# A change to a kernel

A Trainium2 kernel in raw Bass. Each change is traced through the code before it is run; then its result is given, and at the end why.

## The inputs

From the reference program:

~~~python
D_MODEL = 2048
BATCH = 1
SEQ = 256
DEPTH = 1
MLA_HEADS = 16
MLA_QK_DIM = 128
MLA_V_DIM = 128
MLA_Q_RANK = 512
MLA_KV_RANK = 256
IDX_HEADS = 16
IDX_DIM = 64
IDX_TOPK_MAX = 256
Q_BLOCK = 128
GLA_HEADS = 4
GLA_KEY_DIM = D_MODEL // 2
GLA_VAL_DIM = D_MODEL
GLA_GATE_RANK = 16
GLA_GATE_TAU = 16.0
GLA_CHUNK = 64
FFN_HIDDEN = -(-8 * D_MODEL // (3 * 256)) * 256
N_MIXERS = 2
DEEPNORM_ALPHA = (2 * DEPTH) ** 0.25
DEEPNORM_BETA = (8 * DEPTH) ** -0.25
NORM_EPS = 1e-5
kernel_name = "hybrid_dsa_gla_deepnorm"
_drawn_inputs = setup_inputs
def setup_inputs(seed: int = 0) -> dict:
    key = jax.random.key(seed)
    ks = iter(jax.random.split(key, 64))
    def nrm(shape, scale):
        return jax.random.normal(next(ks), shape, jnp.float32) * scale
    def gain(n):
        return 1.0 + nrm((n,), 0.02)
    D, F = D_MODEL, FFN_HIDDEN
    beta = DEEPNORM_BETA
    inp = {"x": nrm((BATCH, SEQ, D), 1.0)}
    inp["l0_w_in"] = nrm((D, MLA_Q_RANK + MLA_KV_RANK + IDX_DIM + IDX_HEADS), D ** -0.5)
    inp["l0_q_norm"] = gain(MLA_Q_RANK)
    inp["l0_kv_norm"] = gain(MLA_KV_RANK)
    inp["l0_w_uq"] = nrm((MLA_Q_RANK, MLA_HEADS * MLA_QK_DIM), MLA_Q_RANK ** -0.5)
    inp["l0_w_qidx"] = nrm((MLA_Q_RANK, IDX_HEADS * IDX_DIM), MLA_Q_RANK ** -0.5)
    inp["l0_w_uk"] = nrm((MLA_HEADS, MLA_QK_DIM, MLA_KV_RANK), MLA_KV_RANK ** -0.5)
    inp["l0_w_uv"] = nrm((MLA_HEADS, MLA_KV_RANK, MLA_V_DIM), MLA_KV_RANK ** -0.5)
    inp["l0_w_out"] = nrm((MLA_HEADS * MLA_V_DIM, D), beta * (MLA_HEADS * MLA_V_DIM) ** -0.5)
    inp["l0_ln1_g"] = gain(D)
    inp["l0_ln1_b"] = nrm((D,), 0.02)
    inp["l0_ffn_gate"] = nrm((D, F), D ** -0.5)
    inp["l0_ffn_up"] = nrm((D, F), D ** -0.5)
    inp["l0_ffn_down"] = nrm((F, D), beta * F ** -0.5)
    inp["l0_ln2_g"] = gain(D)
    inp["l0_ln2_b"] = nrm((D,), 0.02)
    inp["l1_w_in"] = nrm((D, 2 * GLA_KEY_DIM + 2 * GLA_VAL_DIM + GLA_GATE_RANK), D ** -0.5)
    inp["l1_w_gk_up"] = nrm((GLA_GATE_RANK, GLA_KEY_DIM), GLA_GATE_RANK ** -0.5)
    inp["l1_b_gk"] = nrm((GLA_KEY_DIM,), 0.1)
    inp["l1_head_norm"] = gain(GLA_VAL_DIM // GLA_HEADS)
    inp["l1_w_out"] = nrm((GLA_VAL_DIM, D), beta * GLA_VAL_DIM ** -0.5)
    inp["l1_ln1_g"] = gain(D)
    inp["l1_ln1_b"] = nrm((D,), 0.02)
    inp["l1_ffn_gate"] = nrm((D, F), D ** -0.5)
    inp["l1_ffn_up"] = nrm((D, F), D ** -0.5)
    inp["l1_ffn_down"] = nrm((F, D), beta * F ** -0.5)
    inp["l1_ln2_g"] = gain(D)
    inp["l1_ln2_b"] = nrm((D,), 0.02)
    return inp
def setup_inputs(seed=0):
    import zlib
    import numpy as np
    out = dict(_drawn_inputs(seed))
    spreads = {}
    factors = {'l0_q_norm': 5.219,
     'l0_kv_norm': 8.0,
     'l0_ln1_g': 2.674,
     'l0_ln1_b': 2.734,
     'l0_ln2_g': 2.791,
     'l0_ln2_b': 2.75}
    for name, (base, spread) in spreads.items():
        noise = np.random.default_rng([zlib.crc32(name.encode()), seed]).standard_normal(out[name].shape)
        drawn = base * np.exp(spread * noise) if base else spread * noise
        out[name] = __import__('jax').numpy.asarray(drawn.astype(out[name].dtype))
    for name, factor in factors.items():
        out[name] = (out[name] * factor).astype(out[name].dtype)
    return out
~~~

## The kernel

This version passes the check below. Parts that the changes do not touch are left out, as marked.

~~~python
from contextlib import ExitStack
import numpy as np
import concourse.bass as bass
from concourse import mybir
F32 = mybir.dt.float32
F32R = mybir.dt.float32r
ACT = mybir.ActivationFunctionType
ALU = mybir.AluOpType
AX = mybir.AxisListType
P = 128
D = 2048
S = 256
TOK = S // P
KD = D // P
Q_RANK = 512
KV_RANK = 256
IDX_DIM = 64
IDX_HEADS = 16
HEADS = 16
HD = 128
TOPK = min(256, S // 4)
FFN = 5632
KF = FFN // P
ALPHA = 2.0 ** 0.25
EPS = 1e-5
ATTN_SCALE = HD ** -0.5
IDX_SCALE = (IDX_HEADS ** -0.5) * (IDX_DIM ** -0.5)
W_IN = Q_RANK + KV_RANK + IDX_DIM + IDX_HEADS
KQ = Q_RANK // P
KV = KV_RANK // P
GH = 4
GROUPS = HEADS // GH
KEYS = S + P
MASKED = 1e30
NOT_CAUSAL = -3.0e38
TAKEN = -3.4e38
NOT_TAKEN = -3.2e38
RAW_ELEMS = 2048
HALF = RAW_ELEMS // 2
RING = 4
IN_COLS = S + W_IN
IN_SLOTS = 7
IN_RING = 3
IN_HELD = 6
IN_CUT = S + Q_RANK
IN_EARLY = 2
HIGH_FIRST = 4
IN_SPLITS = KD + HIGH_FIRST
WARM = 4
TURN_AT = 2
TURN_OUT = (4, 5, 6, 7)
R_QIDX = IN_SPLITS // 2
R_GROUP = 12
R_OUT = R_GROUP + 2 * GROUPS
R_FFN = R_OUT + KD
R_DOWN = R_FFN + 2 * KF
POOL_NORM = HEADS - GH
EARLY = 6
TILE_AFTER = (6, 10)
PIECE_OF = {s: s + EARLY for s in range(4 * GROUPS - EARLY)}
MORE = range(2 * R_GROUP + 4, 2 * R_GROUP + 8)
SPLIT_OF = {s: 2 * R_GROUP + 10 + s for s in range(10)}
SPLIT_OF.update({13: 2 * R_OUT + 4, 15: 2 * R_OUT + 5, 17: 2 * R_OUT + 6, 18: 2 * R_OUT + 7})
RELU = 3
CHUNKS = D // 512
LAST_PARTS = ((0, 0, 512), (1, 0, 512), (2, 0, 256), (2, 256, 512))
GC = 512
COL_GROUPS = D // GC
OUT_K = HALF // GC
OUT_HALVES = KD // OUT_K
M_PIECE = (1, 1, 2, 2)
M_PER_GROUP = sum(M_PIECE)
M_GROUP = 4
M_OUT = M_GROUP + GROUPS * M_PER_GROUP
M_DOWN = M_OUT + COL_GROUPS
def first_bank(s):
    g, j = divmod(s, 4)
    return M_GROUP + M_PER_GROUP * g + sum(M_PIECE[:j])
FC = 2 * P
TILES = FFN // FC
TILE_HALVES = KD // 2
GU_EARLY = 5
T1_CHUNKS = (2, 3, 0, 1)
T1_HALVES = (4, 5, 6, 7, 0, 1, 2, 3)
USED_FFN = KD - 1 + (OUT_HALVES - 1) * COL_GROUPS
USED_DOWN = USED_FFN + 3 + (TILE_HALVES - 1) * (TILES - 1)
PAIRS = TILES // 2
BLOCKS = 3
PAIR_K = 2 * BLOCKS
PLAIN = (KD - PAIR_K) // 2
PLAIN_SLOTS = 4
P1, P5, P6, P7, P2, P3, P4 = range(7)
def ffn_sequence():
    steps = []
    for p in range(1, PAIRS):
        for product, end in zip((P1, P5, P6, P7), range(1, PLAIN)):
            steps += [(p, "two", product), (p, "third", product), (p - 1, "second", end)]
        steps += [(p, part, product) for product in (P2, P3) for part in ("two", "third")]
        steps += [(p, "first", 0), (p, "two", P4), (p, "third", P4)]
        steps += [(p, "first", n) for n in range(1, PLAIN)] + [(p, "second", 0)]
    steps += [(PAIRS - 1, "second", n) for n in range(1, PLAIN)]
    return tuple(steps)
FFN_STEPS = ffn_sequence()
HID_AT = 2
BLOCK_MOVES = 16 * 16
V_FFN = 2 * R_FFN
HALVES_1 = TILE_HALVES - PLAIN + 1
V_PAIRS = V_FFN + TILE_HALVES + HALVES_1
V_DOWN = V_PAIRS + len(FFN_STEPS)
V_OF = {step: V_PAIRS + n for n, step in enumerate(FFN_STEPS)}
FFN_ENDS = tuple(sorted([V_OF[p, "second", PLAIN - 1] for p in range(PAIRS)]
                        + [V_OF[p, "first", PLAIN - 1] for p in range(1, PAIRS)]))
USED_PAIRS = USED_FFN + 3 + HALVES_1
Q_FACTOR = ("a11", "s1", "s2", "s3", "a12", "s4", "a22")
DOWN_QUADS = (0, 2, 4, 6, 8, 10, 12)
DOWN_PAIRS = 2
B11, B21, B12, B22 = range(4)
S3, S2, S4 = range(3)
T1, T3, T2, T4 = range(4)
Q_BLOCK = (B11, B21, B11, B22, B12, B11, B21)
Q_SUM = {2: T1, 4: T3, 5: T2, 6: T4}
PRODUCTS = 7
FOLDS = 8
REST = ((18, 19), (20, 21)), ((14, 15), (16, 17), (18, 19), (20, 21))
def down_plan():
    slots, units = [], []
    def slot(pair, kind, tiles):
        slots.append((pair, kind, tiles))
        return len(slots) - 1
    for pair in range(DOWN_PAIRS):
        between = [1, 3, 5, 7, 9, 11, 13]
        if pair == 0:
            first = [(tile, slot(pair, "both", (tile,))) for tile in between[:4]]
            between = between[4:] + [14, 15, 16, 17]
            for tiles in (first[:2], first[2:3], first[3:]):
                for col in range(2):
                    units += [(pair, b, 2 * col, 2, ("plain", tile, col)) for tile, b in tiles]
        steps = []
        for q, (tile, other) in enumerate(zip(DOWN_QUADS, between)):
            b, c = slot(pair, "both", (tile,)), slot(pair, "both", (other,))
            product = [(pair, b, Q_BLOCK[n], 1, ("product", q, n)) for n in range(PRODUCTS)]
            halves = [(pair, c, 2 * col, 2, ("plain", other, col)) for col in range(2)]
            cut = 2 - q % 2
            steps += product[:cut] + halves[:1] + product[cut:cut + 4] + halves[1:] + product[cut + 4:]
        units += steps
        for col in range(2):
            for tiles in REST[pair]:
                b = slot(pair, f"n{col + 1}", tiles)
                units += [(pair, b, 2 * n, 2, ("plain", tile, col)) for n, tile in enumerate(tiles)]
    return slots, units
DOWN_SLOTS, DOWN_UNITS = down_plan()
RING_BLOCKS = 2 * RING
LAST_LATE = RING
LAST_TURN = 5
LAST_HID = 13
def ring_places():
    widths = [1 if kind == "third" else 2 for _, kind, _ in FFN_STEPS]
    widths += [unit[3] for unit in DOWN_UNITS[:len(DOWN_UNITS) - LAST_LATE]]
    at, places, before = 0, {}, {}
    held = {x: V_PAIRS - RING + x // 2 for x in range(RING_BLOCKS)}
    for v, width in enumerate(widths, V_PAIRS):
        if at + width > RING_BLOCKS:
            at = 0
        places[v], before[v] = at, max(held[x] for x in range(at, at + width))
        held.update((x, v) for x in range(at, at + width))
        at = (at + width) % RING_BLOCKS
    return places, before
PLACES, BEFORE = ring_places()
FREED = {v: min(w for w in BEFORE if BEFORE[w] >= v) for v in range(V_PAIRS, V_DOWN)}
SLOT_FIRST = tuple(min(u for u, unit in enumerate(DOWN_UNITS) if unit[1] == b) for b in range(len(DOWN_SLOTS)))
SLOT_LAST = tuple(max(u for u, unit in enumerate(DOWN_UNITS) if unit[1] == b) for b in range(len(DOWN_SLOTS)))
LAST_OF = tuple(max(u for u, unit in enumerate(DOWN_UNITS) if unit[0] == pair and unit[4][0] == "plain"
                    and unit[4][2] == col) for pair in range(DOWN_PAIRS) for col in range(2))
FIRST_REST = tuple(min(u for u, unit in enumerate(DOWN_UNITS) if unit[0] == pair
                       and DOWN_SLOTS[unit[1]][1] == f"n{col + 1}") for pair in range(DOWN_PAIRS) for col in range(2))
LAST_PRODUCT = tuple(max(u for u, unit in enumerate(DOWN_UNITS) if unit[0] == pair and unit[4][0] == "product")
                     for pair in range(DOWN_PAIRS))
PAIR_FIRST = (0, FIRST_REST[1] + 2 * len(REST[0]))
FIRST_N2 = tuple(min(u for u, unit in enumerate(DOWN_UNITS) if unit[0] == 1 and unit[4][0] == kind and unit[4][2] == n)
                 for kind, n in (("product", 3), ("plain", 1)))
AFTER_IN = {R_QIDX: IN_SPLITS - 3, R_QIDX + 1: IN_SPLITS - 2, R_QIDX + 2: IN_SPLITS, R_QIDX + 3: IN_SPLITS}
def in_parts(k):
    if k < HIGH_FIRST:
        return (2 * k, 0, S), (2 * k + 1, IN_CUT, IN_COLS)
    return ((k + HIGH_FIRST, 0, IN_COLS),)
def fills(r):
    return (r - R_QIDX) // RING + 1
def layer_kernel(nc, a):
    ctx = ExitStack()
    with ctx:
        def sb(name, shape, dt=F32):
            return ctx.enter_context(nc.sbuf_tensor(name, shape, dt))
        def sem(name):
            return ctx.enter_context(nc.semaphore(name))
        raw = sb("raw", [P, RING, RAW_ELEMS])
        w_hi = sb("w_hi", [P, RING, HALF], F32R)
        w_lo = sb("w_lo", [P, RING, HALF], F32R)
        base_a = nc.sbuf_base
        act_t = sb("act_t", [P, KD, 2, S], F32R)
        base_r = nc.sbuf_base
        hid_t = sb("hid_t", [P, KF, 2, S], F32R)
        base_x = nc.sbuf_base
        xn = sb("xn", [P, TOK, D])
        sb("s_rest", [P, len(DOWN_QUADS) * 2 * 3 * P + 2 * 4 * 2 * P - TOK * D])
        s_gate = nc.alloc_sbuf_tensor_at("s_gate", [P, 2, 4, 2, P], F32R, offset=base_x)
        s_t = nc.alloc_sbuf_tensor_at("s_t", [P, len(DOWN_QUADS), 2, 3, P], F32R, offset=base_x + 2 * 4 * 2 * P * 4)
        s_sum = nc.alloc_sbuf_tensor_at("s_sum", [P, len(DOWN_QUADS), 2, 3, P], F32, offset=base_x + 2 * 4 * 2 * P * 4)
        ident = sb("ident", [P, P])
        diag = sb("diag", [P, P])
        hid = sb("hid", [P, 2, TOK, FC])
        base_t = nc.sbuf_base
        turned = sb("turned", [P, 4, 2, 2, TOK, 32])
        y_s = nc.alloc_sbuf_tensor_at("y_s", [P, 2 * FC], F32, offset=base_t)
        stats = sb("stats", [P, TOK, COL_GROUPS * 6])
        small = sb("small", [P, 28])
        def at(base):
            offset = [base]
            def place(name, shape, dt=F32):
                t = nc.alloc_sbuf_tensor_at(name, shape, dt, offset=offset[0])
                offset[0] += int(np.prod(shape[1:])) * 4
                return t
            return place
# ... lines 223 to 244 left out
        down_lo = place("down_lo", [P, RING, HALF], F32R)
        place = at(base_r)
        o_t = place("o_t", [P, HEADS, 2, S], F32R)
        relu = place("relu", [P, RELU, KEYS])
        neg_s = place("neg_s", [P, 2, KEYS])
        prob = place("prob", [P, 3, KEYS])
        prob_t = place("prob_t", [P, 2, KEYS])
        v_b = place("v_b", [P, TOK, GH * HD])
        place = at(base_r)
        more_hi = place("more_hi", [P, 4, HALF], F32R)
        more_lo = place("more_lo", [P, 4, HALF], F32R)
        place = at(base_r + 2 * IN_HELD * IN_COLS * 4)
        PROJ = Q_RANK + KV_RANK + 2 * IDX_DIM + IDX_HEADS
        proj = place("proj", [P, TOK, PROJ])
        cq_t = place("cq_t", [P, KQ, 2, S], F32R)
        ckv_t = place("ckv_t", [P, KV, 2, S], F32R)
        kidx_t = place("kidx_t", [P, S])
        qidx_t = place("qidx_t", [P, IDX_HEADS * IDX_DIM // P, S])
        sq = place("sq", [P, Q_RANK])
        not_causal = place("not_causal", [P, KEYS])
        masked = place("masked", [P, P])
        rms_g = place("rms_g", [P, KQ + KV])
        ln1_rows = at(base_r + (KF * 2 * S - 2 * D) * 4)("ln1_rows", [P, 2, D])
        place = at(base_r + (KF * 2 * S - 2 * D) * 4)
        s_third = place("s_third", [P, 2, 4, P], F32R)
        third_raw = place("third_raw", [P, RAW_ELEMS])
        local = place("local", [P, 4, 2, 2, TOK, 32])
        x1_t = at(base_r)("x1_t", [P, BLOCKS, 2, S])
        g_sum = nc.alloc_sbuf_tensor_at("g_sum", [P, 4, BLOCKS, P], F32, offset=base_t - TOK * FC * 4)
        quad_1 = at(base_r + RAW_ELEMS * 4)("quad_1", [P, BLOCKS, RAW_ELEMS])
        place = at(base_a)
        x1 = place("x1", [P, TOK, D])
        ln2_rows = place("ln2_rows", [P, 2, D])
        ssq = small[:, 0:4]
        rms_v = small[:, 4:8]
        rstd4 = small[:, 8:12]
        rms_r = small[:, 24:28]
        mean_var = small[:, 12:16]
        eps = small[:, 16:17]
        ln_s = small[:, 18:20]
        ln_r = small[:, 20:22]
        table_in = sb("table_in", [P, 2])
        row_min = sb("row_min", [P, 2, TOK])
        row_sum = sb("row_sum", [P, 2, TOK])
        row_inv = sb("row_inv", [P, 2, TOK])
        acc = ctx.enter_context(nc.psum_tensor("acc", [P, 4, 512], F32))
        tp = ctx.enter_context(nc.psum_tensor("tp", [P, 4, 512], F32))
        raw_full = [sem(f"raw_full{i}") for i in range(RING)]
        in_first = [sem(f"in_first{i}") for i in range(IN_EARLY)]
        in_full = [sem(f"in_full{i}") for i in range(IN_SLOTS)]
        in_q_hi = sem("in_q_hi")
        in_q_lo = sem("in_q_lo")
        table_set = sem("table_set")
        rms_full = sem("rms_full")
        xn_full = sem("xn_full")
        ln1_rows_full = sem("ln1_rows_full")
        ln2_rows_full = sem("ln2_rows_full")
        out_done = sem("out_done")
        hi_done = sem("hi_done")
        lo_done = sem("lo_done")
        pe_used = sem("pe_used")
        ident_done = sem("ident_done")
        ssq_done = sem("ssq_done")
        rms_var = sem("rms_var")
        rms_sqrt = sem("rms_sqrt")
        rms_inv = sem("rms_inv")
        proj_done = sem("proj_done")
        proj_q0_done = sem("proj_q0_done")
        proj_q1_done = sem("proj_q1_done")
        proj_t = sem("proj_t")
        c_hi = sem("c_hi")
        c_lo = sem("c_lo")
        in_q_full = sem("in_q_full")
        in_kv_full = sem("in_kv_full")
        acc_full = sem("acc_full")
        acc_t0_full = sem("acc_t0_full")
        taken = sem("taken")
        logits_full = sem("logits_full")
        relu_done = sem("relu_done")
        score_step = sem("score_step")
        mask_set = sem("mask_set")
        mask_done = sem("mask_done")
        top_step = sem("top_step")
        bias_raw = sem("bias_raw")
        bias_done = sem("bias_done")
        qk_full = sem("qk_full")
        neg_done = sem("neg_done")
        min_done = sem("min_done")
        exp_done = sem("exp_done")
        inv_done = sem("inv_done")
        prob_done = sem("prob_done")
        pt_full = sem("pt_full")
        pt_done = sem("pt_done")
        pv_full = sem("pv_full")
        o_hi = sem("o_hi")
        o_lo = sem("o_lo")
        res_done = sem("res_done")
        stat_done = sem("stat_done")
        aggr_done = sem("aggr_done")
        eps_set = sem("eps_set")
        sqrt_done = sem("sqrt_done")
        diag_done = sem("diag_done")
        shift_full = sem("shift_full")
        y_gained = sem("y_gained")
        rstd_done = sem("rstd_done")
        x1_scaled = sem("x1_scaled")
        x1_done = sem("x1_done")
        xt_full = sem("xt_full")
        xt_hi = sem("xt_hi")
        xt_lo = sem("xt_lo")
        out_begun = sem("out_begun")
        ffn_full = sem("ffn_full")
        ffn_sig = sem("ffn_sig")
        ffn_hid = sem("ffn_hid")
        local_done = sem("local_done")
        ffn_turned = sem("ffn_turned")
        ffn_hi = sem("ffn_hi")
        ffn_lo = sem("ffn_lo")
        plain_full = [sem(f"plain_full{i}") for i in range(PLAIN_SLOTS)]
        quad_full = [sem(f"quad_full{i}") for i in range(BLOCKS)]
        g_step = sem("g_step")
        g_hi = sem("g_hi")
        g_lo = sem("g_lo")
        t1_done = sem("t1_done")
        t2_done = sem("t2_done")
        t3_done = sem("t3_done")
        t4_done = sem("t4_done")
        seeded = sem("seeded")
        y_taken = sem("y_taken")
        y_added = sem("y_added")
        s_step = sem("s_step")
        s_hi = sem("s_hi")
        s_lo = sem("s_lo")
        x1_stored = sem("x1_stored")
        x1_back = sem("x1_back")
        down_hi_done = sem("down_hi_done")
        down_lo_done = sem("down_lo_done")
        down_used = sem("down_used")
        t_done = sem("t_done")
        fold_done = sem("fold_done")
        u2_seeded = sem("u2_seeded")
        y_scaled = sem("y_scaled")
        y_done = sem("y_done")
        block = ctx.enter_context(nc.Block())
        raw_in = raw[:].rearrange("p r e -> p (r e)")[:, 0:IN_SLOTS * IN_COLS]\
            .rearrange("p (n e) -> p n e", e=IN_COLS)
        hid_flat = hid_t[:].rearrange("p k h s -> p (k h s)")
        def flat(name):
            return a[name].rearrange("n p e -> (n p) e")
        w_out_rows = flat("w_out")
        w_gu, w_pairs = a["w_gu"], a["w_pairs"]
        ring_hi, ring_lo = (w[:].rearrange("p r e -> p (r e)") for w in (w_hi, w_lo))
        def used_out(g, h):
            n = OUT_HALVES - 1
            return (pe_used, KD - 1 + n * g + h + 1) if h < n else (acc_full, M_OUT + g + 1)
        def used_ffn(i, h):
            n = TILE_HALVES - 1
            return (pe_used, USED_FFN + 3 + n * (i - 1) + h + 1) if h < n else (ffn_full, i + 1)
        def hid_of(p, x):
            tiles = hid_flat[:, p * 8 * S:(p + 1) * 8 * S].rearrange("p (i c x s) -> p i c x s", i=2, c=2, x=2)
            return tiles[:, :, :, x, :]
        def hid_blocks(p, x):
            return hid_of(p, x).rearrange("p i c (t n s) -> p (i c) t n s", t=TOK, n=4)
        turned_blocks = turned[:].rearrange("p n i c t s -> p (i c) t n s")
        def used_step(v):
            if v < V_PAIRS:
                return used_ffn(1, v - V_FFN - TILE_HALVES)
            if v in FFN_ENDS:
                return ffn_full, 2 + FFN_ENDS.index(v)
            return pe_used, USED_PAIRS + v - V_PAIRS + 1 - sum(end < v for end in FFN_ENDS)
        def ring(v, width):
            return slice(PLACES[v] * GC, (PLACES[v] + width) * GC)
        def plain_index(p, tile, n):
            return 2 * PLAIN * (p - 1) + (n if tile == "first" else PLAIN + n)
        def plain_raw(m):
            n = m % PLAIN_SLOTS
            return raw[:, n // 2, n % 2 * HALF:(n % 2 + 1) * HALF]
        def two(p, block):
            return (quad_1[:, 0:2, :] if p == 1 else raw[:, 2:4, :])[:, :, block * GC:(block + 1) * GC]
        def third(p, block):
            return (quad_1[:, 2, :] if p == 1 else third_raw[:])[:, block * GC:(block + 1) * GC]
        def by_quad(w):
            return w.rearrange("p (q e) -> p q e", q=2)
        def banks_of(i):
            if i == 0:
                return acc[:, 0:2, :]
            if i % 2 == 0:
                return acc[:, 2:4, :]
            return acc[:, 0:2, :] if i // 2 % 2 == 1 else tp[:, 0:2, :]
        def down_slot(b):
            return (b + 2) % RING
        def down_fill(b):
            return fills(R_FFN + RING + down_slot(b)) + b // RING + 1
        def used_unit(u):
            if u in LAST_OF:
                return acc_full, M_DOWN + LAST_OF.index(u) + 1
            return down_used, u + 1 - sum(end < u for end in LAST_OF)
        def unit_parts(u):
            width = DOWN_UNITS[u][3]
            if V_DOWN + u not in PLACES:
                n = u - len(DOWN_UNITS) + LAST_LATE
                return down_hi[:, n, :], down_lo[:, n, :]
            cols = ring(V_DOWN + u, width)
            return ring_hi[:, cols], ring_lo[:, cols]
        def block_of(b, block, width=1):
            return raw[:, down_slot(b), block * GC:(block + width) * GC]
        def split_place(v):
            return (more_hi, more_lo) if v in MORE else (w_hi, w_lo)
        def before_split(v):
            if v < 2 * R_QIDX + RING or v in MORE:
                return None
            return used_static(v - RING if v - RING not in MORE else v - 2 * RING)
        values = (v_a[:, 0, :, :], v_a[:, 1, :, :], v_b)
        def used_static(v):
            if v < 2 * R_GROUP:
                return acc_full, v - 2 * R_QIDX + 1
            if v < 2 * R_OUT:
                return acc_full, first_bank(v - 2 * R_GROUP + 1)
            return used_out(*divmod(v - 2 * R_OUT, OUT_HALVES))
        @block.sync
        def _(sp):
            def load(r, slot, dst_elems, src):
                sp.wait_ge(lo_done, AFTER_IN.get(r, 2 * r - 6) if isinstance(r, int) else 2 * r - 6)
                sp.dma_start(raw[:, slot, 0:dst_elems], src).then_inc(raw_full[slot], 16)
            for k in range(IN_EARLY):
                sp.dma_start(raw_in[:, k, 0:IN_CUT], a["x_w"][k][:, 0:IN_CUT]).then_inc(in_first[k], 16)
                sp.dma_start(raw_in[:, k, IN_CUT:IN_COLS], a["x_w"][k][:, IN_CUT:IN_COLS]).then_inc(in_full[k], 16)
            for k in range(IN_EARLY, KD):
                if k >= IN_SLOTS:
                    sp.wait_ge(lo_done, in_parts(k - IN_SLOTS)[-1][0] + 1)
                sp.dma_start(raw_in[:, k % IN_SLOTS, :], a["x_w"][k]).then_inc(in_full[k % IN_SLOTS], 16)
            def rows(dst, first, full):
                for n in range(2):
                    row = a["ln_rows"][first + n:first + n + 1, :].broadcast_to([P, D])
                    sp.dma_start(dst[:, n, :], row).then_inc(full, 16)
            for n in range(2):
                load(R_QIDX + n, (R_QIDX + n) % RING, RAW_ELEMS, a["w_qidx"][n])
            for g in range(GROUPS):
                r = R_GROUP + 2 * g
                load(r, r % RING, RAW_ELEMS, a["w_uq"][g])
                load(r + 1, (r + 1) % RING, RAW_ELEMS, a["w_ukv"][g])
                if g == 0:
                    sp.dma_start(xn[:], a["x"].rearrange("(t p) d -> p t d", p=P)).then_inc(xn_full, 16)
            with sp.Fori(0, COL_GROUPS) as g:
                for j in range(RING):
                    load(R_OUT + RING * g + j, j, RAW_ELEMS,
                         w_out_rows[bass.ds(g * P, P), j * RAW_ELEMS:(j + 1) * RAW_ELEMS])
            sp.wait_ge(pv_full, HEADS)
            rows(ln1_rows, 0, ln1_rows_full)
            def load_tile(i):
                for j in range(RING):
                    load(R_FFN + RING * i + j, j, RAW_ELEMS, w_gu[i][:, j * RAW_ELEMS:(j + 1) * RAW_ELEMS])
            def load_quad(p, q):
                if p == 1:
                    sp.wait_ge(acc_full, M_OUT + COL_GROUPS)
                    dst = quad_1[:, q, :]
                else:
                    sp.wait_ge(lo_done, V_OF[p - 1, "two" if q < 2 else "third", P4] + 1)
                    dst = raw[:, 2 + q, :] if q < 2 else third_raw[:]
                sp.dma_start(dst, w_pairs[p - 1][:, q * RAW_ELEMS:(q + 1) * RAW_ELEMS]).then_inc(quad_full[q], 16)
            def load_plain(p, n):
                m = 2 * PLAIN * (p - 1) + n
                if m < PLAIN_SLOTS:
                    sp.wait_ge(lo_done, V_FFN + TILE_HALVES + m + 1)
                else:
                    before = divmod(m - PLAIN_SLOTS, 2 * PLAIN)
                    tile, h = divmod(before[1], PLAIN)
                    sp.wait_ge(lo_done, V_OF[before[0] + 1, ("first", "second")[tile], h] + 1)
                e0 = BLOCKS * RAW_ELEMS + n * HALF
                sp.dma_start(plain_raw(m), w_pairs[p - 1][:, e0:e0 + HALF]).then_inc(plain_full[m % PLAIN_SLOTS], 16)
            def load_down(b):
                if b < 2:
                    sp.wait_ge(lo_done, V_OF[PAIRS - 1, "two", P4] + 1)
                elif b < RING:
                    sp.wait_ge(lo_done, V_OF[PAIRS - 1, "second", PLAIN - 3 + 2 * (b - 2)] + 1)
                else:
                    sp.wait_ge(down_lo_done, SLOT_LAST[b - RING] + 1)
                sp.dma_start(raw[:, down_slot(b), :], a["w_down"][b]).then_inc(raw_full[down_slot(b)], 16)
            def move_blocks(p):
                sp.wait_ge(local_done, p + 1)
                for n in range(4):
                    for b in range(4):
                        sp.dma_start(turned[32 * b:32 * b + 32, n, :, :, :, :], local[32 * n:32 * n + 32, b, :, :, :, :])\
                          .then_inc(ffn_turned, 16)
            x1_rows = a["out"].rearrange("(t p) d -> p t d", p=P)
            load_tile(0)
            for q in range(2):
                load_quad(1, q)
            load_tile(1)
            load_quad(1, 2)
            sp.wait_ge(x1_done, TOK * CHUNKS)
            sp.dma_start(x1_rows, xn[:]).then_inc(x1_stored, 16)
            for n in range(PLAIN_SLOTS):
                load_plain(1, n)
            for p in range(1, PAIRS):
                for n in range(PLAIN_SLOTS if p == 1 else 0, 2 * PLAIN):
                    load_plain(p, n)
                    if n in (PLAIN, PLAIN + 1) and p == PAIRS - 1:
                        load_down(n - PLAIN)
                    if n == PLAIN_SLOTS and p < PAIRS - 1:
                        load_quad(p + 1, 0)
                        load_quad(p + 1, 1)
                    if n == PLAIN_SLOTS + 1:
                        if p < PAIRS - 1:
                            load_quad(p + 1, 2)
                        move_blocks(p - 1)
            for b in range(2, RING):
                load_down(b)
            sp.wait_ge(ffn_full, TILES)
            sp.wait_ge(x1_stored, 16)
            sp.dma_start(x1[:], x1_rows).then_inc(x1_back, 16)
            move_blocks(PAIRS - 1)
            for b in range(RING, 2 * RING):
                load_down(b)
            rows(ln2_rows, 2, ln2_rows_full)
            for b in range(2 * RING, len(DOWN_SLOTS)):
                load_down(b)
            def store(n, t, c, c0=0, c1=512):
                sp.wait_ge(y_done, n)
                sp.dma_start(a["out"][t * P:(t + 1) * P, c * 512 + c0:c * 512 + c1],
                             x1[:, t, c * 512 + c0:c * 512 + c1]).then_inc(out_done, 16)
            for c in range(CHUNKS):
                store(c + 1, 0, c)
            store(CHUNKS + 1, 1, CHUNKS - 1)
            for n, (c, c0, c1) in enumerate(LAST_PARTS):
                store(CHUNKS + 2 + n, 1, c, c0, c1)
            sp.wait_ge(out_done, 16 * (CHUNKS + 1 + len(LAST_PARTS)))
        @block.scalar
        def _(act):
            def load_table(func):
                act.activation(table_in[:, 1:2], table_in[:, 0:1], func)
            act.wait_ge(table_set, 1)
            load_table(ACT.Sqrt)
            def hi_in(k):
                slot = k % IN_SLOTS
                for v, c0, c1 in in_parts(k):
                    if k < IN_EARLY and c0 < IN_CUT:
                        act.wait_ge(in_first[k], 16)
                    else:
                        act.wait_ge(in_full[slot], 16 * (k // IN_SLOTS + 1))
                    if k < KD - IN_HELD:
                        if k >= IN_RING:
                            act.wait_ge(pe_used, k - IN_RING + 1)
                        dst = in_hi[:, k % IN_RING, c0:c1]
                    else:
                        dst = held_hi[:, k - KD + IN_HELD, c0:c1]
                    act.activation(dst, raw_in[:, slot, c0:c1], ACT.Copy).then_inc(hi_done, 1)
            def hi_static(v):
                r, half = divmod(v, 2)
                if half == 0:
                    act.wait_ge(raw_full[r % RING], 16 * fills(r))
                if before_split(v) is not None:
                    act.wait_ge(*before_split(v))
                act.activation(split_place(v)[0][:, v % RING, :], raw[:, r % RING, half * HALF:(half + 1) * HALF],
                               ACT.Copy).then_inc(hi_done, 1)
            def take(m, dst):
                act.wait_ge(acc_full, m + 1)
                src = acc[:, m % 4, :]
                if len(dst.shape) == 3:
                    src = src.rearrange("p (n s) -> p n s", s=S)
                act.activation(dst, src, ACT.Copy).then_inc(taken, 1)
            def take_qidx(m):
                take(m, qidx_t[:, 2 * m:2 * m + 2, :])
            def take_piece(s):
                g, j = divmod(s, 4)
                m = first_bank(s)
                if j < 2:
                    take(m, q_t[:, g % 2, 2 * j:2 * j + 2, :])
                elif j == 2:
                    for n in range(2):
                        take(m + n, k_t[:, g % 2, 2 * n:2 * n + 2, :])
                else:
                    for t in range(TOK):
                        take(m + t, values[g % 3][:, t, :])
            for k in range(KD):
                hi_in(k)
            for half in range(2):
                hi_static(2 * R_QIDX + half)
            def square(n, src, width):
                if n > 0:
                    act.wait_ge(ssq_done, n)
                act.activation(sq[:, 0:width], src, ACT.Square,
                               accum_out=ssq[:, n:n + 1]).then_inc(ssq_done, 1)
            c_kv, c_idx = Q_RANK, Q_RANK + KV_RANK
            c_end = c_idx + 2 * IDX_DIM + IDX_HEADS
            def take_kv(t):
                act.wait_ge(in_kv_full, t + 1)
                act.activation(proj[:, t, c_kv:c_idx + IDX_DIM], acc[:, 2 * t + 1, 0:KV_RANK + IDX_DIM],
                               ACT.Copy).then_inc(proj_done, 1)
                act.activation(proj[:, t, c_idx + IDX_DIM:c_end], acc[:, 2 * t + 1, KV_RANK:W_IN - Q_RANK],
                               ACT.Copy).then_inc(proj_done, 1)
                act.wait_ge(proj_done, 2 * t + 1)
                square(TOK + t, proj[:, t, c_kv:c_idx], KV_RANK)
            for t in range(TOK):
                act.wait_ge(in_q_full, t + 1)
                square(t, acc[:, 2 * t, :], Q_RANK)
            act.wait_ge(rms_var, 1)
            act.activation(rms_v[:, 0:TOK], rstd4[:, 0:TOK], ACT.Sqrt).then_inc(rms_sqrt, 1)
            act.wait_ge(rms_inv, 4)
# ... lines 644 to 647 left out
            def c_hi_step(n):
                act.wait_ge(proj_t, n + 1)
                dst = cq_t[:, n, 0, :] if n < KQ else ckv_t[:, n - KQ, 0, :]
                act.activation(dst, tp[:, n % 4, (n // 4) * S:(n // 4 + 1) * S], ACT.Copy,
                               scale=rms_g[:, n:n + 1]).then_inc(c_hi, 1)
            for n in range(KQ):
# ... lines 654 to 708 left out
            def hi_loop(used, raw_count, half, slot, n=HALF, first=None):
                first = half * n if first is None else first
                if half == 0:
                    act.wait_ge(raw_full[slot], 16 * raw_count)
                act.wait_ge(*used)
                act.activation(w_hi[:, (2 * slot + half) % RING, 0:n], raw[:, slot, first:first + n],
                               ACT.Copy).then_inc(hi_done, 1)
            def out_half(h, g):
                hi_loop(used_out(g, h - 4) if h >= 4 else used_out(g - 1, h + 4), fills(R_OUT + h // 2) + g,
                        h % 2, h // 2)
            with act.Fori(1, COL_GROUPS - 1) as g:
                for h in range(OUT_HALVES):
                    out_half(h, g)
            def hi_static_to(dst, used, r, half):
                if half == 0:
                    act.wait_ge(raw_full[r % RING], 16 * fills(r))
                if used is not None:
                    act.wait_ge(*used)
                act.activation(dst, raw[:, r % RING, half * HALF:(half + 1) * HALF], ACT.Copy).then_inc(hi_done, 1)
            for h in range(OUT_HALVES):
                r = R_OUT + RING * (COL_GROUPS - 1) + h // 2
# ... lines 730 to 735 left out
            def sqrt_step(t, n):
                act.wait_ge(aggr_done, n)
                act.activation(ln_s[:, t:t + 1], mean_var[:, 2 * t + 1:2 * t + 2], ACT.Sqrt,
                               bias=eps).then_inc(sqrt_done, 1)
            def turned_hi(t, n):
                c = T1_CHUNKS[n] if t == 1 else n
                act.wait_ge(xt_full, CHUNKS * t + n + 1)
                src = tp[:, c, :].rearrange("p (k s) -> p k s", s=P)
                act.activation(act_t[:, 4 * c:4 * c + 4, 0, t * P:(t + 1) * P], src, ACT.Copy).then_inc(xt_hi, 1)
            def late_hi(h):
                hi_static_to(w_hi[:, h % RING, :], used_out(COL_GROUPS - 1, h), R_FFN + h // 2, h % 2)
# ... lines 747 to 759 left out
            def silu_step(i):
                act.wait_ge(ffn_full, i + 1)
                if i == 1:
                    act.wait_ge(g_lo, 1)
                if i > 1:
                    act.wait_ge(local_done, i // 2)
                act.activation(hid[:, i % 2, :, :], banks_of(i)[:, :, 0:FC], ACT.Silu).then_inc(ffn_sig, 1)
            def hid_hi(p):
                act.wait_ge(ffn_turned, BLOCK_MOVES * (p + 1))
                if p < len(DOWN_QUADS):
                    act.wait_ge(s_step, 4 * p + 2)
                act.activation(hid_blocks(p, 0), turned_blocks, ACT.Copy).then_inc(ffn_hi, 1)
            def hi_1(h):
                used = used_ffn(0, h + RING) if h < RING else used_ffn(1, h - RING)
                hi_loop(used, fills(R_FFN + h // 2) + 1, h % 2, h // 2)
            def gate_sums_hi():
                act.wait_ge(x1_stored, 16)
                act.wait_ge(g_step, 5)
                act.activation(s_gate[:, 0, :, :, :], g_sum[:, :, 0:2, :], ACT.Copy)
                act.activation(s_third[:, 0, :, :], g_sum[:, :, 2, :], ACT.Copy).then_inc(g_hi, 1)
            SOURCE = {P1: B11, P5: B11, P6: B11, P7: B12, P2: B21, P3: B22, P4: B21}
# ... lines 781 to 815 left out
            def before_hi(v):
                for p in range(1, PAIRS):
                    first, second = banks_of(2 * p), banks_of(2 * p + 1)
                    for n, dst, sign in ((P1, first[:, 0, :], 1.0), (P6, second[:, 0, :], -1.0),
                                         (P7, first[:, 1, :], 1.0)):
                        if v == FREED[V_OF[p, "third", n]]:
                            if n == P1:
                                act.wait_ge(ffn_hid, 2 * p - 1)
                            act.wait_ge(*used_step(V_OF[p, "third", n]))
                            act.activation(dst, second[:, 1, :], ACT.Copy, scale=sign).then_inc(seeded, 1)
                    if v == V_OF[p, "two", P4]:
                        act.wait_ge(*used_step(V_OF[p, "third", P5]))
# ... lines 828 to 878 left out
        def _(dve):
            def in_query(k):
                cols = slice(S, IN_CUT)
                return raw_in[:, k, cols], in_hi[:, k % IN_RING, cols], in_lo[:, k % IN_RING, cols]
            def in_q_hi_step(k):
                raw_, hi_, _ = in_query(k)
                dve.wait_ge(in_first[k] if k < IN_EARLY else in_full[k], 16)
                if k >= IN_RING:
                    dve.wait_ge(pe_used, k - IN_RING + 1)
                dve.tensor_copy(hi_, raw_).then_inc(in_q_hi, 1)
            def in_q_lo_step(k):
                raw_, hi_, lo_ = in_query(k)
                dve.wait_ge(in_q_hi, k + 1)
                dve.tensor_tensor(lo_, raw_, hi_, ALU.subtract).then_inc(in_q_lo, 1)
# ... lines 893 to 903 left out
            def lo_static(v):
                r, half = divmod(v, 2)
                dve.wait_ge(hi_done, v + 1)
                dve.tensor_tensor(w_lo[:, v % RING, :], raw[:, r % RING, half * HALF:(half + 1) * HALF],
                                  w_hi[:, v % RING, :], ALU.subtract).then_inc(lo_done, 1)
# ... lines 909 to 928 left out
            def c_lo_step(n):
                dve.wait_ge(c_hi, n + 1)
                hi_, lo_ = (cq_t[:, n, 0, :], cq_t[:, n, 1, :]) if n < KQ else \
                    (ckv_t[:, n - KQ, 0, :], ckv_t[:, n - KQ, 1, :])
                dve.scalar_tensor_tensor(out=lo_, in0=tp[:, n % 4, (n // 4) * S:(n // 4 + 1) * S],
                                         scalar=rms_g[:, n:n + 1], in1=hi_, op0=ALU.mult,
                                         op1=ALU.subtract).then_inc(c_lo, 1)
# ... lines 936 to 965 left out
            for n in range(TOPK // 8):
                src = score if n == 0 else work
                if n > 0:
                    dve.wait_ge(top_step, 4 * n)
                for t, cols in blocks:
                    dve.max(top8[:, t, :], src[:, cols]).then_inc(top_step, 1)
                for t, cols in blocks:
                    dve.wait_ge(top_step, 4 * n + t + 1)
                    dve.match_replace(work[:, cols], top8[:, t, :], src[:, cols], TAKEN).then_inc(top_step, 1)
            dve.wait_ge(top_step, 4 * (TOPK // 8))
            dve.tensor_scalar(key_bias[:], work[:], NOT_TAKEN, MASKED, ALU.is_gt, ALU.mult).then_inc(bias_raw, 1)
# ... lines 977 to 1015 left out
            def lo_loop(v, half, slot, n=HALF, first=None):
                first = half * n if first is None else first
                dve.wait_ge(hi_done, v + 1)
                h = (2 * slot + half) % RING
                dve.tensor_tensor(w_lo[:, h, 0:n], raw[:, slot, first:first + n], w_hi[:, h, 0:n],
                                  ALU.subtract).then_inc(lo_done, 1)
            def residual(x, g, t, m0, n0, scale):
# ... lines 1023 to 1030 left out
                dve.bn_stats(stats[:, t, 6 * g:6 * g + 6], part).then_inc(stat_done, 1)
            def lo_to(dst, src_hi, v, slot, half, n=HALF):
                dve.wait_ge(hi_done, v + 1)
                dve.tensor_tensor(dst, raw[:, slot, half * HALF:half * HALF + n], src_hi,
                                  ALU.subtract).then_inc(lo_done, 1)
            dve.wait_ge(xn_full, 16)
# ... lines 1037 to 1052 left out
            def row_var(t, n):
                dve.wait_ge(stat_done, TOK * COL_GROUPS * ((n + 1) // 2) - 1 + t)
                dve.bn_aggr(mean_var[:, 2 * t:2 * t + 2], stats[:, t, :]).then_inc(aggr_done, 1)
            def row_rstd(t, n):
                dve.wait_ge(sqrt_done, n)
                dve.reciprocal(ln_r[:, t:t + 1], ln_s[:, t:t + 1]).then_inc(rstd_done, 1)
                dve.wait_ge(rstd_done, n)
            def row_stats(t, n):
                row_var(t, n)
                row_rstd(t, n)
            def centre(x, t, c, rows_, scaled):
                part = x[:, t, c * 512:(c + 1) * 512]
                src = acc[:, 3, :] if (t, c) == (1, 3) else part
                dve.scalar_tensor_tensor(out=part, in0=src, scalar=mean_var[:, 2 * t:2 * t + 1],
                                         in1=rows_[:, 0, c * 512:(c + 1) * 512], op0=ALU.subtract,
                                         op1=ALU.mult).then_inc(scaled, 1)
            def shift(x, t, c, rows_, scaled, done, n=None):
                part = x[:, t, c * 512:(c + 1) * 512]
                dve.wait_ge(scaled, CHUNKS * t + (c if n is None else n) + 1)
                dve.scalar_tensor_tensor(out=part, in0=part, scalar=ln_r[:, t:t + 1],
                                         in1=rows_[:, 1, c * 512:(c + 1) * 512], op0=ALU.mult,
                                         op1=ALU.add).then_inc(done, 1)
            def normalize(x, t, rows_, scaled, done):
                for c in range(CHUNKS):
                    centre(x, t, c, rows_, scaled)
                    if c > 0:
                        shift(x, t, c - 1, rows_, scaled, done)
                shift(x, t, CHUNKS - 1, rows_, scaled, done)
            def turned_lo(t, n):
                c = T1_CHUNKS[n] if t == 1 else n
                dve.wait_ge(xt_hi, CHUNKS * t + n + 1)
                dve.tensor_tensor(act_t[:, 4 * c:4 * c + 4, 1, t * P:(t + 1) * P],
                                  tp[:, c, :].rearrange("p (k s) -> p k s", s=P),
                                  act_t[:, 4 * c:4 * c + 4, 0, t * P:(t + 1) * P], ALU.subtract).then_inc(xt_lo, 1)
            def late_lo(h):
                lo_loop(2 * R_FFN + h, h % 2, h // 2)
            def last_residual(x, scale, n_acc, n_res):
                part = x[:, 0, 3 * GC:4 * GC]
                dve.wait_ge(acc_t0_full, n_acc)
                dve.scalar_tensor_tensor(out=part, in0=part, scalar=scale, in1=acc[:, 2, :], op0=ALU.mult,
                                         op1=ALU.add).then_inc(res_done, 1)
                dve.wait_ge(res_done, n_res)
                dve.bn_stats(stats[:, 0, 18:24], part).then_inc(stat_done, 1)
# ... lines 1096 to 1103 left out
            def centre_1(n):
                centre(xn, 1, T1_CHUNKS[n], ln1_rows, x1_scaled)
            def shift_1(n):
                shift(xn, 1, T1_CHUNKS[n], ln1_rows, x1_scaled, x1_done, n)
# ... lines 1108 to 1124 left out
            def gate_up(i):
                dve.wait_ge(ffn_sig, i + 1)
                dve.tensor_tensor(hid[:, i % 2, :, :], hid[:, i % 2, :, :], banks_of(i)[:, :, FC:2 * FC],
                                  ALU.mult).then_inc(ffn_hid, 1)
            def turn_hid(p):
                dve.wait_ge(ffn_hid, 2 * p + 2)
                if p > 0:
                    dve.wait_ge(ffn_turned, BLOCK_MOVES * p)
                for i in range(2):
                    dst = local[:, :, i, :, :, :].rearrange("p b c t s -> p t c b s")
                    src = hid[:, i, :, :].rearrange("p t (c b s) -> p t c b s", c=2, b=4)
                    last = dve.transpose(dst, src)
                last.then_inc(local_done, 1)
            def hid_lo(p):
                dve.wait_ge(ffn_hi, p + 1)
                dve.tensor_tensor(hid_blocks(p, 1), turned_blocks, hid_blocks(p, 0), ALU.subtract).then_inc(ffn_lo, 1)
            LOW_OF = {P1: B11, P5: B11, P6: B11, P7: B12, P2: B21, P3: B22, P4: B21}
            def lo_step(p, kind, n):
# ... lines 1143 to 1152 left out
                else:
                    cols, h = ring(v, 2), HALVES_1 + n - 1
                    src = plain_raw(plain_index(p, kind, n)) if p > 0 else \
                        raw[:, h // 2, h % 2 * HALF:(h % 2 + 1) * HALF]
                    dve.tensor_tensor(ring_lo[:, cols], src, ring_hi[:, cols], ALU.subtract).then_inc(lo_done, 1)
            def sum_1(p, kind):
                part = two if kind == "two" else third
                dve.tensor_tensor(part(p, B11), part(p, B11), part(p, B12), ALU.add).then_inc(t1_done, 1)
            def sum_3(p, kind):
                part = two if kind == "two" else third
                dve.tensor_tensor(part(p, B12), part(p, B12), part(p, B22), ALU.add).then_inc(t3_done, 1)
            def sum_2(p, kind):
                part = two if kind == "two" else third
                dve.tensor_tensor(part(p, B11), part(p, B11), part(p, B22), ALU.add).then_inc(t2_done, 1)
            def sum_4(p, kind):
                part = two if kind == "two" else third
                dve.wait_ge(t2_done, 2 * (p - 1) + (1 if kind == "two" else 2))
                dve.tensor_tensor(part(p, B21), part(p, B11), part(p, B21), ALU.add).then_inc(t4_done, 1)
            def before_lo(v):
                for i, end in enumerate(FFN_ENDS):
                    if v == FREED[end]:
                        gate_up(1 + i)
                for p in range(1, PAIRS):
                    if v == V_OF[p, "second", HID_AT] + 1:
                        hid_lo(p - 1)
            def add_y(p):
                second = banks_of(2 * p + 1)
                dve.wait_ge(y_taken, p)
                dve.wait_ge(*used_step(V_OF[p, "third", P3]))
                dve.tensor_tensor(second[:, 0, :], y_s[:], second[:, 0, :], ALU.add).then_inc(y_added, 1)
                dve.wait_ge(seeded, 3 * p)
                dve.tensor_tensor(second[:, 1, :], y_s[:], second[:, 1, :], ALU.subtract).then_inc(y_added, 1)
# ... lines 1185 to 1204 left out
            def down_lo_unit(u):
                _, b, block, width, _ = DOWN_UNITS[u]
                hi_, lo_ = unit_parts(u)
                dve.wait_ge(down_hi_done, u + 1)
                dve.tensor_tensor(lo_, block_of(b, block, width), hi_, ALU.subtract).then_inc(down_lo_done, 1)
            def t_sum(u):
                pair, b, _, _, (_, q, n) = DOWN_UNITS[u]
                if n >= 4:
                    return
                dst, x, y = ((B11, B11, B12), (B12, B12, B22), (B11, B11, B22), (B21, B11, B21))[n]
                if n == 3:
                    dve.wait_ge(t_done, 4 * (len(DOWN_QUADS) * pair + q) + 3)
                dve.tensor_tensor(block_of(b, dst), block_of(b, x), block_of(b, y), ALU.add).then_inc(t_done, 1)
            product_1, y, product_6, product_7 = (tp[:, n, :] for n in range(4))
            u2, u3 = (hid[:, n, :, :].rearrange("p t f -> p (t f)") for n in range(2))
# ... lines 1220 to 1242 left out
            def down_residual(g, t):
                residual(x1, g, t, M_DOWN, TOK * COL_GROUPS, 1.0)
# ... lines 1245 to 1270 left out
            def gain_into(c):
                dve.tensor_tensor(acc[:, c, :], x1[:, 1, c * 512:(c + 1) * 512], ln2_rows[:, 0, c * 512:(c + 1) * 512],
                                  ALU.mult).then_inc(y_gained, 1)
# ... lines 1274 to 1297 left out
        def _(pool):
# ... lines 1299 to 1317 left out
            def lo_pool(v):
                pool.wait_ge(hi_done, v + 1)
                pool.wait_ge(lo_done, v)
                w = v % RING
                pool.tensor_tensor(more_lo[:, w, :], raw[:, v // 2 % RING, v % 2 * HALF:(v % 2 + 1) * HALF],
                                   more_hi[:, w, :], ALU.subtract).then_inc(lo_done, 1)
# ... lines 1324 to 1343 left out
            pool.tensor_tensor(g_s4, a12, g_s2, ALU.add).then_inc(g_step, 1)
            a11, a12, a21, a22 = (turned[:, :, 0, c, t, :] for t in range(TOK) for c in range(2))
            def factor_sums(q):
                s2, s3, s4 = (s_sum[:, q, 1, n, :].rearrange("p (n s) -> p n s", n=4) for n in (S2, S3, S4))
                pool.wait_ge(ffn_turned, BLOCK_MOVES * (q + 1))
                pool.tensor_tensor(s3, a11, a21, ALU.subtract).then_inc(s_step, 1)
                pool.wait_ge(s_step, 4 * q + 1)
# ... lines 1351 to 1355 left out
            def factor_low(q):
                pool.wait_ge(s_hi, q + 1)
                pool.tensor_tensor(s_t[:, q, 1, :, :], s_sum[:, q, 1, :, :], s_t[:, q, 0, :, :],
                                   ALU.subtract).then_inc(s_lo, 1)
# ... lines 1360 to 1387 left out
            def in_wait(k):
                pe.wait_ge(lo_done, in_parts(k)[-1][0] + 1)
# ... lines 1390 to 1424 left out
            def turn(t, tiles):
                for n in tiles:
                    last = pe.transpose(tp[:, n % 4, (n // 4) * S + t * P:(n // 4) * S + (t + 1) * P],
                                        proj[:, t, n * P:(n + 1) * P], ident[:])
                    if t == TOK - 1:
                        last.then_inc(proj_t, 1)
# ... lines 1431 to 1506 left out
            def product(bank0, t, lhs, k, parts, w, n, start, stop, resumed=False):
                for x, part in ((0, parts[0]), (0, parts[1]), (1, parts[0])):
                    last = pe.matmul(acc[:, bank0 + t, :], lhs[:, k, x, t * P:(t + 1) * P],
                                     part[:, w, n * GC:(n + 1) * GC],
                                     start=(start and x == 0 and part is parts[0]), stop=(stop and x == 1),
                                     skip_group_check=resumed)
                return last
            def wide(bank0, lhs, w, k_n, stop):
                def of(t, k, n):
                    return product(bank0, t, lhs, k, (w_hi, w_lo), w, n, k == 0, stop and (k, n) == k_n[-1])
# ... lines 1517 to 1663 left out
            def factor(q, what, x):
                if what[0] == "s":
                    n = int(what[1]) - 1
                    return s_gate[:, x, n, q, :] if q < 2 else s_third[:, x, n, :]
                t, k = int(what[1]) - 1, int(what[2]) - 1
                return act_t[:, 2 * q + k, x, t * P:(t + 1) * P]
# ... lines 1670 to 1788 left out
_OUT = ((1, S, D), "float32")
def kernel(**inputs):
# ... lines 1791 to 1793 left out
    def k_tiles(m, cols):
        k, n = m.shape
        return m.reshape(k // P, P, n // cols, cols).transpose(2, 1, 0, 3).reshape(n // cols, P, -1)
# ... lines 1797 to 1802 left out
    def down_slot(pair, kind, tiles):
        if kind == "both":
            return down[tiles[0], :, :, pair].transpose(1, 2, 0, 3).reshape(P, -1)
        return down[list(tiles), :, :, pair, int(kind[1]) - 1].transpose(2, 0, 1, 3).reshape(P, -1)
# ... lines 1807 to 1825 left out
    for name, value in arrays.items():
        value = np.ascontiguousarray(value)
        feed["in_" + name] = value
        aps[name] = nc.dram_tensor("in_" + name, value.shape, mybir.dt.from_np(value.dtype),
                                   kind="ExternalInput").ap()
    aps["out"] = nc.dram_tensor("out_0", (S, D), F32, kind="ExternalOutput").ap()
    layer_kernel(nc, aps)
# ... lines 1833 to 1835 left out
~~~

## The check

Each version is built for the chip and then run in the instruction-level simulator with its race detector on. The run must end, and the outputs must be finite and agree with the reference within bounds. A version can fail by a data race, a semaphore race, a deadlock, NaN or inf, wrong values, a read of memory that it has not written, or a refusal by the build. The simulator fills memory that was never written with NaN and refuses most reads of bytes that still belong to an earlier tile.

## Change 1, to the kernel above

~~~diff
--- before.py
+++ after.py
@@ -522,10 +522,11 @@
                 sp.dma_start(raw[:, down_slot(b), :], a["w_down"][b]).then_inc(raw_full[down_slot(b)], 16)
             def move_blocks(p):
                 sp.wait_ge(local_done, p + 1)
-                for n in range(4):
-                    for b in range(4):
-                        sp.dma_start(turned[32 * b:32 * b + 32, n, :, :, :, :], local[32 * n:32 * n + 32, b, :, :, :, :])\
-                          .then_inc(ffn_turned, 16)
+                for b in range(4):
+                    src = local[:, b, :, :, :, :].rearrange("(n p) c i t s -> p n (c i t s)", n=4)
+                    print(src)
+                    dst = turned[32 * b:32 * b + 32, :, :, :, :, :].rearrange("p n c i t s -> p n (c i t s)")
+                    sp.dma_start(dst, src).then_inc(ffn_turned, 16)
             x1_rows = a["out"].rearrange("(t p) d -> p t d", p=P)
             load_tile(0)
             for q in range(2):
~~~

### Trace

1. The one hunk, in `move_blocks(p)` on the sync queue.
 - The double loop over `n` and `b` (16 DMAs) becomes a loop over `b` alone (4 DMAs).
 - Source: `local[:, b, ...]` viewed as `"(n p) c i t s -> p n (c i t s)"`. Destination: `turned[32 * b:32 * b + 32, ...]` viewed as `"p n c i t s -> p n (c i t s)"`.
 - `print(src)` runs only while the program is being written.
 - Each DMA still does `.then_inc(ffn_turned, 16)`. `sp.wait_ge(local_done, p + 1)` stays, and `BLOCK_MOVES = 16 * 16` is not in the diff.

2. Shapes first. `local` is [128, 4, 2, 2, TOK, 32] with TOK = 2, so `local[:, b]` is [128, 2, 2, 2, 32]. Splitting 128 as (n=4, p=32) gives [32, 4, 256]. The destination slice is [32, 4, 2, 2, 2, 32], and its view is [32, 4, 256]. The shapes agree, with 32768 elements on each side. The letters c and i are swapped relative to the axes of `local`, but both axes have size 2 and keep their order inside the group, so the merge is harmless.

3. Does the new view name the intended data? The old form put `local[32n + p, b]` into `turned[32b + p, n]`. The new source element (p, n) is partition 32n + p, and the destination is partition 32b + p, entry n. In index terms the mapping is equal.

4. Is the new source operand addressable? Its dim 0 steps one partition with count 32, and its dim 1 steps 32 whole partitions with count 4. The Trainium skill's DMA page states that an SBUF-side pattern whose non-leading dim steps whole partitions builds and runs but mis-addresses, because the partition comes from dim 0 only. On the chip, n = 1, 2, 3 would therefore read elsewhere in the same partitions instead of partitions 32n + p. This is a fault in the data. The page says the form builds, and it does not say how the simulator treats it, so neither a refusal nor a bad read is established here.

5. Next, the semaphore total. Before the change, one call issued 4 × 4 = 16 DMAs of 16 each, which is 256 = `BLOCK_MOVES`. After it, one call adds 4 × 16 = 64. The calls are `move_blocks(p - 1)` for p = 1..10 and `move_blocks(PAIRS - 1)`. With TILES = 5632 / 256 = 22 and PAIRS = 11, that makes 11 calls, or 704 at the end against 2816 before.

6. Who waits on `ffn_turned`?
 - `hid_hi(p)` on ScalarE: `act.wait_ge(ffn_turned, BLOCK_MOVES * (p + 1))`, so 256 for p = 0.
 - `turn_hid(p)` on VectorE: for p > 0, `BLOCK_MOVES * p`, so 256 for p = 1.
 - `factor_sums(q)` on GpSimd: `BLOCK_MOVES * (q + 1)`, so 256 for q = 0.
 None of these thresholds was scaled. In the printed lines the only increment is the one in `move_blocks`.

7. Could later calls supply the missing 192 for the first wait? Reaching 256 takes four calls, p = 0..3. After `move_blocks(0)` the value is 64. `move_blocks(1)` begins with `sp.wait_ge(local_done, 2)`. The second increment of `local_done` comes from `last.then_inc(local_done, 1)` in `turn_hid(1)`, which sits behind `dve.wait_ge(ffn_turned, 256)`. So sync waits for VectorE while VectorE waits for sync, with `ffn_turned` at 64 and `local_done` at 1. The cycle closes whatever the timing.

8. Could another path break the cycle? ScalarE's `hid_hi(0)` waits for 256 as well, so `ffn_hi` does not reach 1 and `hid_lo(0)` stays at its `dve.wait_ge(ffn_hi, p + 1)`. GpSimd stops in `factor_sums(0)` at its first printed wait. Nothing printed adds to `ffn_turned` from those engines.

9. Do the four DMAs race with each other? For different `b` they write disjoint partition quarters of `turned` and only read `local`. The retained wait on `local_done` puts the transposes of pair p ahead of them. No new overlap appears in their intended ranges.

10. The hidden parts of `factor_sums` and `lo_step`, and the omitted call sites, cannot lower the quoted thresholds. A builder check on the view of step 4 is not visible.

11. Weighing: two faults stand. The partition-stepping source is wrong by the DMA page's rule but is stated to build, and its effect in the simulator is open. The count is certain: 64 arrives where 256 is awaited, and the second move cannot be issued until that wait passes. The run is expected to stop with `ffn_turned` at 64 before any output is compared. The remaining doubt is an earlier refusal or a bad read from the new source view.

Verdict before the run: it deadlocks (chance of passing: 2 in 100).

### Result

The version was refused by the build.

~~~text
AssertionError: Cannot rearrange SBTensorHandle or PSumTensorHandle across different partitions
  line 1833, in kernel: layer_kernel(nc, aps)
  line 464, in layer_kernel: @block.sync
  line 551, in _: move_blocks(p - 1)
  line 526, in move_blocks: src = local[:, b, :, :, :, :].rearrange("(n p) c i t s -> p n (c i t s)", n=4)
~~~

## Why change 1 failed

Another version passed the same check. Against the failing version:

~~~diff
--- before.py
+++ after.py
@@ -102,7 +102,7 @@
     return tuple(steps)
 FFN_STEPS = ffn_sequence()
 HID_AT = 2
-BLOCK_MOVES = 16 * 16
+BLOCK_MOVES = 4 * 16
 V_FFN = 2 * R_FFN
 HALVES_1 = TILE_HALVES - PLAIN + 1
 V_PAIRS = V_FFN + TILE_HALVES + HALVES_1
@@ -357,6 +357,8 @@
         ffn_sig = sem("ffn_sig")
         ffn_hid = sem("ffn_hid")
         local_done = sem("local_done")
+        blocks_stored = sem("blocks_stored")
+        blocks_out = nc.dram_tensor("hid_blocks", (P, 4, 256), F32, kind="Internal").ap()
         ffn_turned = sem("ffn_turned")
         ffn_hi = sem("ffn_hi")
         ffn_lo = sem("ffn_lo")
@@ -520,13 +522,17 @@
                 else:
                     sp.wait_ge(down_lo_done, SLOT_LAST[b - RING] + 1)
                 sp.dma_start(raw[:, down_slot(b), :], a["w_down"][b]).then_inc(raw_full[down_slot(b)], 16)
+            def turn_out(p):
+                sp.wait_ge(local_done, p + 1)
+                sp.dma_start(blocks_out[:], local[:].rearrange("p b c i t s -> p b (c i t s)")).then_inc(blocks_stored, 16)
+            def turn_back(p):
+                sp.wait_ge(blocks_stored, 16 * (p + 1))
+                for b in range(4):
+                    dst = turned[32 * b:32 * b + 32, :, :, :, :, :].rearrange("p n c i t s -> p n (c i t s)")
+                    sp.dma_start(dst, blocks_out.rearrange("(n p) b e -> b p n e", n=4)[b]).then_inc(ffn_turned, 16)
             def move_blocks(p):
-                sp.wait_ge(local_done, p + 1)
-                for b in range(4):
-                    src = local[:, b, :, :, :, :].rearrange("(n p) c i t s -> p n (c i t s)", n=4)
-                    print(src)
-                    dst = turned[32 * b:32 * b + 32, :, :, :, :, :].rearrange("p n c i t s -> p n (c i t s)")
-                    sp.dma_start(dst, src).then_inc(ffn_turned, 16)
+                turn_out(p)
+                turn_back(p)
             x1_rows = a["out"].rearrange("(t p) d -> p t d", p=P)
             load_tile(0)
             for q in range(2):
~~~

The refused line is `src = local[:, b, :, :, :, :].rearrange("(n p) c i t s -> p n (c i t s)", n=4)`. `local` is an SBUF tensor and its first axis is the partition axis. The pattern splits the 128 partitions into n = 4 by p = 32 and moves n into a later dim, which would step 32 whole partitions. The rule comes from the message: "Cannot rearrange SBTensorHandle or PSumTensorHandle across different partitions". The assertion is raised while the block for sync is being written, at the first call, `move_blocks(p - 1)` with p = 1 and b = 0, so `print(src)` is not reached.

The repair cures this. `turn_out` stores `local` with "p b c i t s -> p b (c i t s)", which leaves the partition axis alone, into the DRAM tensor `blocks_out`. The split "(n p) b e -> b p n e" is then made on that DRAM tensor, which has no partition axis. `turn_back` waits `blocks_stored` at 16 * (p + 1) before it reads.

Reuse of `blocks_out` is also ordered. `turn_out(p)` waits `local_done` at p + 1, and for p > 0 `turn_hid(p)` gives that only after `ffn_turned` reaches `BLOCK_MOVES * p`, which the DMAs of the earlier `turn_back` calls supply.

On a chip. The build refuses this version, so no program exists and nothing reaches a chip.

The trace in hindsight. Step 4 found the right operand and left open whether it is refused. The false step is the weighing in step 11, with its verdict of a deadlock: it took the Trainium skill's DMA page, which says of an SBUF view such as `(k p) f -> p k f` that it "Builds and runs but mis-addresses", as the word on this builder. Here the message disagrees with that page: this `rearrange` refuses the view. Steps 10 and 11 left a refusal as a remaining doubt, though it would come before any wait is executed.

The printed code gave a hint. The printed rearrangements of on-chip tensors, such as "p r e -> p (r e)", keep p alone in front, while regroupings such as "(t p) d -> p t d" act on `a["x"]` and `a["out"]`, which are DRAM.

The count in steps 5 to 7 holds on paper: 4 × 16 = 64 arrives where 256 is awaited. That deadlock is not run. The passing version does not have it, since `BLOCK_MOVES` becomes 4 * 16 and `turn_back` issues four DMAs.

To carry over. When a change merges DMAs by rearranging an SBUF tensor of raw Bass (an `SBTensorHandle`, as the message names it), check first whether the pattern splits or moves the partition axis; this builder's `rearrange` refuses that on such a handle, and a build refusal comes ahead of any miscounted wait.
